# A change to a kernel

A Trainium2 kernel in raw Bass. Each change is traced through the code before it is run; then its result is given, and at the end why.

## The inputs

From the reference program:

~~~python
D_MODEL = 1024
BATCH = 1
SEQ = 256
DEPTH = 1
MEM_LEN = 256
RMS_EPS = 1e-6
SB_HEADS = 16
SB_HEAD_DIM = 64
SB_WIDTH = SB_HEADS * SB_HEAD_DIM
SB_BLOCK = 128
SSM_EXPAND = 2
SSM_INNER = SSM_EXPAND * D_MODEL
SSM_HEAD_DIM = 64
SSM_HEADS = SSM_INNER // SSM_HEAD_DIM
SSM_GROUPS = 4
SSM_STATE = 128
SSM_CONV = 4
SSM_CHUNK = 128
SSM_CONV_DIM = SSM_INNER + 2 * SSM_GROUPS * SSM_STATE
XA_HEADS = 4
XA_HEAD_DIM = D_MODEL // XA_HEADS
FFN_HIDDEN = ((8 * D_MODEL + 767) // 768) * 256
IN_SIZES = (SB_WIDTH, SB_WIDTH, SB_WIDTH, SSM_INNER, SSM_CONV_DIM, SSM_HEADS, D_MODEL, D_MODEL)
IN_WIDTH = 3 * SB_WIDTH + SSM_INNER + SSM_CONV_DIM + SSM_HEADS + 2 * D_MODEL
DEPTH_2 = 2
N_MIXERS = 3
HEAD_DIM = 64
N_MIX_HEADS = 12
MIX_WIDTH = N_MIX_HEADS * HEAD_DIM
N_MEM_HEADS = 4
MEM_WIDTH = N_MEM_HEADS * HEAD_DIM
OUT_WIDTH = MIX_WIDTH + MEM_WIDTH
Q_BLOCK = 128
MLA_Q_RANK = 256
MLA_KV_RANK = 128
MLA_NOPE_DIM = 64
MLA_ROPE_DIM = 32
MLA_V_DIM = 64
ROPE_THETA = 10000.0
def setup_inputs(seed=0):
    out = dict(first_inputs(seed))
    for name, value in second_inputs(seed + 1).items():
        if name != "x":
            out[name + "_2"] = value
    return out
def setup_inputs(seed=0):
    import zlib
    import numpy as np
    out = dict(_drawn_inputs(seed))
    spreads = {}
    factors = {'conv_b': 5.692,
     'g_ssm_norm': 3.977,
     'g_post_mix': 3.158,
     'g_pre_xa': 4.147,
     'g_mem': 2.731,
     'g_post_xa': 3.94,
     'g_pre_ffn': 3.745,
     'g_post_ffn': 5.345,
     'norm_mix_2': 3.481,
     'mem_norm_2': 8.0,
     'mem_q_gain_2': 8.0,
     'mem_k_gain_2': 8.0,
     'fox_q_gain_2': 8.0,
     'fox_k_gain_2': 8.0,
     'mla_qa_norm_2': 8.0,
     'mla_kva_norm_2': 5.242,
     'mla_q_gain_2': 8.0,
     'mla_k_gain_2': 8.0,
     'ffn_conv_b_2': 8.0}
    for name, (base, spread) in spreads.items():
        noise = np.random.default_rng([zlib.crc32(name.encode()), seed]).standard_normal(out[name].shape)
        drawn = base * np.exp(spread * noise) if base else spread * noise
        out[name] = jnp.asarray(drawn.astype(out[name].dtype))
    for name, factor in factors.items():
        out[name] = (out[name] * factor).astype(out[name].dtype)
    return out
~~~

## The kernel

This version passes the check below. Parts that the changes do not touch are left out, as marked.

~~~python
from contextlib import ExitStack
import math
import concourse.bass as bass
from concourse import mybir
F32 = mybir.dt.float32
F32R = mybir.dt.float32r
I32 = mybir.dt.int32
ALU = mybir.AluOpType
ACT = mybir.ActivationFunctionType
AX = mybir.AxisListType.X
P = 128
SEQ = 256
MT = SEQ // P
D = 1024
KD = D // P
# ... lines 16 to 26 left out
FFN = 2816
FT = FFN // P
# ... lines 29 to 65 left out
class Signal:
# ... lines 67 to 70 left out
    def at(self, *key):
        assert key not in self.counts, (self.name, key)
        self.n += 1
        self.counts[key] = self.n * self.unit
        return self.sem, self.unit
    def by(self, *key):
        return self.sem, self.unit if self.known is None else self.known[key]
class Kernel:
# ... lines 79 to 84 left out
    def memory(self):
        nc = self.nc
        self.top = -(-nc.sbuf_base // 64) * 64
# ... lines 88 to 94 stand in the diff
        y_lo_at = self.top - 8 * KD * SEQ
        self.res = self.sb("res", [P, MT, D])
        self.ident, self.ones, self.upto, self.beyond, self.neg_from, self.neg_ones, self.strict, self.causal = (
            self.sb(name, [P, P]) for name in ("ident", "ones", "upto", "beyond", "neg_from", "neg_ones", "strict", "causal"))
        self.half_neg = self.sb("half_neg", [P, 64])
        self.cols = self.sb("cols", [P, 5 * P])
        self.small = self.sb("small", [P, 16])
        self.diag_at = self.top
        self.diag = self.sb("diag", [P, 2, MT, P])
        self.squares = self.sb("squares", [P, 16])
        self.parts = self.sb("norm_parts", [P, 20])
        self.head_cols = self.sb("head_cols", [P, 16])
        self.bcast = self.sb("bcast", [P, 4, 32])
        self.inv_freq = self.sb("inv_freq", [P, 16])
        self.pos_i = self.sb("pos_i", [P, MT], I32)
# ... lines 110 to 113 left out
        self.psum_a, self.psum_b, self.psum_c = (
            self.ctx.enter_context(nc.psum_tensor(n, [P, w], F32)) for n, w in (("psum_a", 1024), ("psum_b", 1024), ("psum_c", 2048)))
# ... lines 116 to 126 left out
        at = self.top
# ... lines 128 to 150 left out
        self.hid = [self.put(n, [P, 2, SEQ], o, F32R) for n, o in (("ffn_hidden_hi", at), ("ffn_hidden_lo", at + 2048))]
        self.pre = self.put("ffn_pre", [P, 2, 2, SEQ], at + 4096)
        self.h32 = self.put("ffn_h32", [P, 2, SEQ], at + 8192)
# ... lines 154 to 159 stand in the diff
        self.fm = self.put("fox_memory_q", [P, MT, MEM_W], at + 18528)
        self.qk_t = self.put("fox_qk_t", [P, 2, 2, SEQ], at + 20576)
        self.fprob = self.put("fox_prob", [P, 2, 2, 512], at + 24672)
# ... lines 163 to 168 left out
        self.k_mem_t = self.put("memory_k_t", [P, 2, SEQ], at + 38496)
# ... lines 170 to 173 left out
        self.k_mem_rows = self.put("memory_k_rows", [P, MT, MEM_W], y_lo_at + half)
# ... lines 175 to 194 left out
    def sb(self, name, shape, dt=F32):
        tensor = self.nc.alloc_sbuf_tensor_at(name, shape, dt, offset=self.top)
        self.top += -(-4 * math.prod(shape[1:]) // 32) * 32
        return tensor
    def put(self, name, shape, offset, dt=F32):
        return self.nc.alloc_sbuf_tensor_at(name, shape, dt, offset=offset)
    def weights(self):
# ... lines 202 to 210 left out
        def halves(unit, mat, col, n=512, k0=0, first=0):
# ... lines 212 to 216 left out
        def ffn(tag, gu, dn):
# ... lines 218 to 265 left out
        for layer in range(2):
# ... lines 267 to 277 left out
        self.bank = {name: (self.psum_a, self.psum_b)[j % 2] for j, (name, _) in enumerate(UNITS)}
# ... lines 279 to 282 left out
        self.before = {name: UNITS[j - 2] for j, (name, _) in enumerate(UNITS) if j >= 2}
        self.col_of, at = {}, 0
# ... lines 285 to 289 left out
    def semaphores(self, known):
        def new(name, unit=1):
            s = Signal(self.nc, self.ctx, name, known, unit)
            self.signals.append(s)
            return s
# ... lines 295 to 311 left out
        self.dt_act, self.dt_dve, self.conv_act, self.conv_dve, self.conv_silu, self.xs_turned, self.xs_act, self.xs_dve = (
            new(n) for n in ("dt_act", "dt_dve", "conv_act", "conv_dve", "conv_silu", "xs_turned", "xs_act", "xs_dve"))
        self.cum_made, self.cum_exp = new("cum_made"), new("cum_exp")
        (self.ssd_rows, self.ssd_cb, self.ssd_bt, self.ssd_bn, self.ssd_xc, self.ssd_xd, self.ssd_cbm, self.ssd_state, self.ssd_state_in,
         self.ssd_off, self.ssd_skip, self.ssd_late, self.ssd_kept, self.ssd_seg, self.ssd_exp, self.ssd_decay, self.ssd_own,
         self.ssd_y) = (new("ssd_" + n) for n in (
             "rows", "cb", "bt", "bn", "xc", "xd", "cbm", "state", "state_in", "off", "skip", "late", "kept", "seg", "exp", "decay",
             "own", "y"))
        self.z_tanh, self.z_read, self.z_gated, self.z_sq, self.z_mean, self.z_root, self.z_norm, self.z_turned, self.z_hi, self.z_lo = (
            new("z_" + n) for n in ("tanh", "read", "gated", "sq", "mean", "root", "norm", "turned", "hi", "lo"))
        self.gate_made = new("gate_made")
        self.merge_made, self.merge_hi, self.merge_lo = (new("merge_" + n) for n in ("made", "hi", "lo"))
        self.rot_step, self.rot_made = new("rot_step"), new("rot_made")
        self.qk_in_v, self.rope_step_pool = new("sm_qk_in_v"), new("hd_rope_pool")
        (self.qk_turned, self.qk_in, self.scored, self.masked, self.peaked, self.peak_in, self.exped, self.inverse, self.normed,
# ... lines 327 to 334 stand in the diff
             "copy_act", "copy_dve", "sq", "sum", "mean", "root", "gate", "gate_act", "cum", "cum_hi", "cum_lo", "rope", "scaled", "p_in_v",
             "k_mem_turned", "k_mem_in", "fox_consts"))
        self.lat_sq, self.lat_mean, self.lat_root, self.k_r_in, self.q_rope_in, self.k_rope_in, self.up_made, self.up_act, self.up_dve, self.extra_in = (
            new(n) for n in ("lat_sq", "lat_mean", "lat_root", "k_r_in", "q_rope_in", "k_rope_in", "up_made", "up_act", "up_dve", "extra_in"))
# ... lines 339 to 352 left out
def tiles_of(x, c):
    return x.rearrange("p (c t) -> p c t", c=c)
def sync_program(k):
    sp = k.nc.sync
    for m, c in PARTS:
        sp.dma_start(k.res[:, m, part(c)], k.ins["x"][0, m * P:(m + 1) * P, part(c)]).then_inc(*k.x_in[m, c].at("x"))
    for p, (key, parts) in enumerate(k.pieces):
# ... lines 360 to 365 left out
def act_split(k, n=2):
    act = k.nc.scalar
    for p in range(k.act_split_at, min(k.act_split_at + n, len(k.pieces))):
        (key, parts), s = k.pieces[p], p % SLOTS
        size = parts[0][1] * parts[0][2]
        act.wait_ge(*k.arrived[s].by(*key, parts[-1][0]))
        if p >= SLOTS:
            act.wait_ge(*k.used.by(*k.pieces[p - SLOTS][0]))
        act.activation(k.w_hi[:, s, 0:size], k.raw[:, s, 0:size], ACT.Copy).then_inc(*k.rounded.at(*key))
    k.act_split_at += n
def dve_split(k, n=2):
    dve = k.nc.vector
    for p in range(k.dve_split_at, min(k.dve_split_at + n, len(k.pieces))):
        (key, parts), s = k.pieces[p], p % SLOTS
        size = parts[0][1] * parts[0][2]
        dve.wait_ge(*k.rounded.by(*key))
# ... lines 382 to 396 stand in the diff
    key, parts = k.pieces[p]
    n = parts[0][1] * parts[0][2] // 2
    return key, parts[-1][0], p % SLOTS, slice(n * h, n * h + n)
def act_split_half(k, h):
    act = k.nc.scalar
    key, last, s, at = half_of(k, k.act_split_at, h)
# ... lines 403 to 408 left out
    key, _, s, at = half_of(k, k.dve_split_at, h)
# ... lines 410 to 413 left out
def three(k, out_ap, l, r, start, stop):
    pe = k.nc.tensor
    pe.matmul(out_ap, l[0], r[0], start=start, stop=False, skip_group_check=True)
    pe.matmul(out_ap, l[0], r[1], start=False, stop=False, skip_group_check=True)
    return pe.matmul(out_ap, l[1], r[0], start=False, stop=stop, skip_group_check=True)
# ... lines 419 to 423 left out
    before, engines = k.before.get(unit, ("", ""))
# ... lines 425 to 429 left out
    pe, ps = k.nc.tensor, k.bank[unit]
# ... lines 431 to 433 left out
        for kt in range(4):
# ... lines 435 to 445 left out
def pe_natural_half(k, ps, key, act_in, n, half, after=None):
# ... lines 447 to 449 left out
    for kt in range(4):
# ... lines 451 to 460 left out
def act_copy_out(k, unit, dst, scale=1.0):
    act, ps = k.nc.scalar, k.bank[unit]
    act.wait_ge(*k.used.by(unit, 1))
    act.activation(dst, tiles_of(ps[:, 0:512], dst.shape[1]), ACT.Copy, scale=scale).then_inc(*k.out_act.at(unit))
def dve_copy_out(k, unit, dst, scale=1.0):
    dve, ps = k.nc.vector, k.bank[unit]
    dve.wait_ge(*k.used.by(unit, 1))
    dve.tensor_scalar(dst, tiles_of(ps[:, 512:1024], dst.shape[1]), scale, None, ALU.mult).then_inc(*k.out_dve.at(unit))
def act_norm(k, tag, src, which=0):
    at = 8 + 4 * which
    k.nc.scalar.activation(k.junk_rows[:, 0, :], src[:, 0, :], ACT.Square, accum_out=k.squares[:, at:at + 1]).then_inc(*k.norm_sq_act.at(tag))
def dve_norm_sums(k, tag, src, which=0):
    dve, at = k.nc.vector, 8 + 4 * which
# ... lines 474 to 480 left out
    pool, at = k.nc.gpsimd, 8 + 4 * which
# ... lines 482 to 484 left out
    dve, at = k.nc.vector, 8 + 4 * which
    dve.wait_ge(*k.norm_root.by(tag))
    dve.tensor_scalar(k.normed_rows[:, 1, :], src[:, 1, :], k.squares[:, at + 3:at + 4], None, ALU.mult).then_inc(*k.scaled_dve.at(tag))
def act_norm_scale(k, tag, src, which=0):
    act, at = k.nc.scalar, 8 + 4 * which
    act.wait_ge(*k.norm_root.by(tag))
    act.activation(k.normed_rows[:, 0, :], src[:, 0, :], ACT.Copy, scale=k.squares[:, at + 2:at + 3]).then_inc(*k.scaled_act.at(tag))
# ... lines 492 to 498 left out
        ps = quarter(k, j)
# ... lines 500 to 504 left out
def pe_turn_by(k, tag, src, diagonal, kd):
    pe = k.nc.tensor
    for j in range(kd):
        ps = quarter(k, j)
        for m in range(MT):
            mm = pe.matmul(ps[:, m * P:(m + 1) * P], src[:, m, j * P:(j + 1) * P], diagonal[:, m, :], start=m == 0, stop=True,
                           skip_group_check=True)
        mm.then_inc(*k.turned.at(tag, j))
def act_turn(k, tag, dst, gain, kd=KD, k_to=0, halves=()):
    act = k.nc.scalar
    for j in range(kd):
# ... lines 516 to 518 left out
        act.activation(dst[0][:, k_to + j, :], quarter(k, j), ACT.Copy,
                       scale=k.cols[:, gain + j:gain + j + 1]).then_inc(*k.hi_made.at(tag, j))
# ... lines 521 to 528 left out
def part(c):
# ... lines 530 to 555 left out
def act_norm_scales(k, tag):
    act = k.nc.scalar
    act.wait_ge(*k.norm_root.by(tag, 1))
    act.activation(k.normed_rows[:, 1, 512:1024], k.res[:, 1, 512:1024], ACT.Copy, scale=k.parts[:, 9:10]).then_inc(*k.scaled_act.at(tag))
def pe_turn_parts(k, tag, whole=True):
# ... lines 561 to 565 left out
    for j in range(4):
        pe.transpose(quarter(k, j)[:, P:2 * P], k.normed_rows[:, 1, j * P:(j + 1) * P], k.ident[:]).then_inc(*k.turned.at(tag, j))
# ... lines 568 to 630 left out
    act.activation(ps[1], ps[1], ACT.Square, accum_out=sums[1]).then_inc(*k.out_act.at(unit))
# ... lines 632 to 682 left out
        for at in range(0, P, ROPE):
# ... lines 684 to 707 left out
        mm = pe.transpose(ps[:, j * P:j * P + n], k.stage[0:n, j, :], k.ident[0:n, 0:n])
# ... lines 709 to 727 left out
        mm = pe.matmul(z[:, b, SEQ:384], k.k_t[r, j, P:SEQ], k.q_t[r, j, P:SEQ], start=False, stop=False, skip_group_check=True)
# ... lines 729 to 736 left out
        mm = pe.matmul(z[:, b, SEQ:384], k.neg_from[:], L[:, SEQ:384], start=False, stop=True, skip_group_check=True)
# ... lines 738 to 750 left out
def act_stick_softplus(k, j):
# ... lines 752 to 755 left out
    act.activation(L, L, ACT.Ln, bias=1.0).then_inc(*k.stick_ln.at(j))
# ... lines 757 to 812 left out
    pe, ps = k.nc.tensor, k.bank["att0"]
    pe.wait_ge(*k.split.by("att0", 1))
    w = piece_of(k, ("att0", 1), 4, 512)
    for kt in range(4):
# ... lines 817 to 868 left out
def act_gate_out(k, c):
    act, ps = k.nc.scalar, k.bank[f"ga{c}"]
    act.wait_ge(*k.used.by(f"ga{c}", 1))
    act.activation(k.merged[:, 4 * c:4 * c + 2, :], tiles_of(ps[:, 0:512], 2), ACT.Copy)
    act.activation(k.merged[:, 4 * c + 2:4 * c + 4, :], tiles_of(ps[:, 512:1024], 2), ACT.Copy).then_inc(*k.out_act.at(f"ga{c}"))
# ... lines 874 to 879 left out
def act_gate(k, unit, dst, c):
    act, ps = k.nc.scalar, k.bank[unit]
    act.wait_ge(*k.used.by(unit, 1))
    act.activation(dst[:, 4 * c:4 * c + 2, :], tiles_of(ps[:, 0:512], 2), ACT.Sigmoid)
    act.activation(dst[:, 4 * c + 2:4 * c + 4, :], tiles_of(ps[:, 512:1024], 2), ACT.Sigmoid).then_inc(*k.out_act.at(unit))
def dve_att(k, c):
    unit = f"att{c}"
    dve, ps = k.nc.vector, k.bank[unit]
# ... lines 888 to 893 left out
def act_dt(k):
# ... lines 895 to 901 left out
    act.activation(tmp, tmp, ACT.Ln, bias=1.0).then_inc(*k.dt_act.at("ln"))
def dve_dt(k):
    dve, ps = k.nc.vector, k.bank["dt"]
# ... lines 905 to 918 left out
    at = k.col_of[name] + tap * (XBC // P) + j
    return k.cols[:, at:at + 1]
def act_conv_first(k, unit, u, tile):
    act, ps = k.nc.scalar, k.bank[unit]
    act.wait_ge(*k.used.by(unit, 1))
    for j in range(4):
        t = act.activation(k.conv[:, u, j, :], ps[:, j * SEQ:(j + 1) * SEQ], ACT.Identity,
                           scale=conv_col(k, "conv_w", 3, tile + j), bias=conv_col(k, "conv_b", 0, tile + j))
        if j % 2:
            t.then_inc(*k.conv_act.at(unit, j // 2))
def act_conv_silu(k, unit, u, dst):
    act = k.nc.scalar
    for half in range(2):
        act.wait_ge(*k.out_dve.by(unit) if half else k.conv_dve.by(unit, 0, 3))
        act.activation(dst[:, 2 * half:2 * half + 2, :], k.conv[:, u, 2 * half:2 * half + 2, :], ACT.Silu).then_inc(*k.conv_silu.at(unit, half))
def dve_conv(k, unit, u, tile):
    dve, ps = k.nc.vector, k.bank[unit]
# ... lines 936 to 966 left out
def pe_cum(k):
# ... lines 968 to 971 left out
    pe.matmul(k.psum_c[:, 64:96], k.beyond[:], adt[:, 0, :], start=False, stop=True, skip_group_check=True).then_inc(*k.cum_made.at())
# ... lines 973 to 990 left out
        ps = k.bank[unit]
# ... lines 992 to 1025 left out
def pe_ssd_scores(k, g):
# ... lines 1027 to 1034 left out
    for c in range(MT):
        mm = pe.matmul(cb[:, P * c:P * c + P], k.b_t[:, g, P * c:P * c + P], k.c_t[:, g, P * c:P * c + P], start=c == 0, stop=True,
                       skip_group_check=True)
    mm.then_inc(*k.ssd_cb.at(g))
    pe.transpose(k.psum_b[:, 0:P], k.b_t[:, g, 0:P], k.ident[:]).then_inc(*k.ssd_bt.at(g))
# ... lines 1040 to 1045 left out
def pe_ssd_off(k, g):
# ... lines 1047 to 1049 left out
    pe.matmul(k.psum_b[:, 512:512 + GW], k.c_t[:, g, P:SEQ], k.state[:, :], start=True, stop=True).then_inc(*k.ssd_off.at(g))
def act_ssd_bn(k, g):
    act = k.nc.scalar
    act.wait_ge(*k.ssd_bt.by(g))
    act.activation(k.b_n[:, g % 2, :], k.psum_b[:, 0:P], ACT.Copy).then_inc(*k.ssd_bn.at(g))
def act_ssd_state(k, g):
# ... lines 1056 to 1059 left out
    act.activation(k.state[:, :], k.psum_b[:, 0:GW], ACT.Copy).then_inc(*k.ssd_state_in.at(g))
# ... lines 1061 to 1136 left out
        at = 512 * c + (4 * q + h) * SSM_HD
        mm = pe.matmul(k.psum_c[:, at:at + SSM_HD], k.rows[:, g % 2, 2 * c + q, h, :], k.xc[:, g % 2, c, 4 * q + h, :],
                       start=q == 0 and h == 0, stop=True, skip_group_check=True)
# ... lines 1140 to 1267 left out
def act_z_tanh(k, g):
# ... lines 1269 to 1272 left out
    for m in range(MT):
        act.activation(k.gated[:, u, m, :], k.bank[unit][:, 512 * m:512 * m + 512], ACT.Tanh, scale=0.5).then_inc(*k.z_tanh.at(g, m))
# ... lines 1275 to 1320 left out
    at = k.col_of["g_ssm_norm"] + g * 4 + j
    return [y[:, g * 4 + j, :] for y in k.Y], k.psum_c[:, 1024 * (g % 2) + j * SEQ:1024 * (g % 2) + (j + 1) * SEQ], k.cols[:, at:at + 1]
def act_z_turn(k, g):
    act = k.nc.scalar
    act.wait_ge(*k.z_turned.by(g))
    for j in range(4):
        (hi, _), src, gain = z_part(k, g, j)
        act.activation(hi, src, ACT.Copy, scale=gain).then_inc(*k.z_hi.at(g, j))
def dve_z_turn(k, g):
    dve = k.nc.vector
    for bank in range(2):
# ... lines 1332 to 1344 left out
        for kt in range(4):
# ... lines 1346 to 1349 left out
def dve_ssm_merge(k, c):
# ... lines 1351 to 1353 left out
    for j in range(2):
# ... lines 1355 to 1361 left out
        dve.tensor_tensor(k.X[1][:, tiles, :], g, k.X[0][:, tiles, :].bitcast(F32), ALU.subtract).then_inc(*k.merge_lo.at(c, j))
def act_ssm_merge(k, c):
    act = k.nc.scalar
    for j in range(2):
        tiles = slice(4 * c + 2 * j, 4 * c + 2 * j + 2)
        act.wait_ge(*k.merge_made.by(c, j, "sum"))
        act.activation(k.X[0][:, tiles, :], k.gate_s[:, tiles, :], ACT.Copy).then_inc(*k.merge_hi.at(c, j))
# ... lines 1369 to 1386 left out
        for part in two_pi:
# ... lines 1388 to 1411 left out
    for m, (lo, hi) in enumerate(row_parts(causal)):
# ... lines 1413 to 1419 left out
    for m, (lo, hi) in enumerate(row_parts(causal)):
        act.activation(prob[:, b, lo:hi], sc[:, lo:hi], ACT.Exp, bias=peak[:, b, m:m + 1],
                       accum_out=total[:, b, m:m + 1]).then_inc(*k.exped.at(i, b, m))
def dve_normalize(k, i, b, prob, total, causal):
# ... lines 1424 to 1427 left out
    for m, (lo, hi) in enumerate(row_parts(causal)):
        dve.tensor_scalar(prob[:, b, lo:hi], prob[:, b, lo:hi], total[:, b, m:m + 1], None, ALU.mult).then_inc(*k.normed.at(i, b, m))
def pe_turn_prob(k, i, b, prob, causal):
    pe, ps = k.nc.tensor, k.psum_c[:, 512 * b:512 * b + 512]
    pe.wait_ge(*k.normed.by(i, b, 1))
    for j, at in enumerate([0, P, SEQ] if causal else [0, SEQ, P, SEQ + P]):
        mm = pe.transpose(ps[:, j * P:(j + 1) * P], prob[:, b, at:at + P], k.ident[:])
# ... lines 1435 to 1447 left out
    pe, ps = k.nc.tensor, k.bank[unit]
    pe.wait_ge(*k.split.by(unit, half))
    w = piece_of(k, (unit, half), 4, 512)
    for kt in range(4):
# ... lines 1452 to 1478 left out
    pe, key = k.nc.tensor, ("xa", i)
# ... lines 1480 to 1515 left out
    kt = 4 * i + 2 * b
# ... lines 1517 to 1520 left out
        key = ("xa", i)
# ... lines 1522 to 1534 left out
def act_cross_out(k, i):
    act, key = k.nc.scalar, ("xa", i)
    for b in range(2):
        (hi, _), o = cross_out(k, i, b)
        act.wait_ge(*k.weighed.by(key, b))
        act.activation(hi, o, ACT.Copy).then_inc(*k.o_hi.at(key, b))
def dve_cross(k):
    for i in range(XA_HEADS // 2):
        key = ("xa", i)
# ... lines 1544 to 1553 left out
def dve_cross_out(k, i):
    dve, key = k.nc.vector, ("xa", i)
    for b in range(2):
        (hi, lo), o = cross_out(k, i, b)
        dve.wait_ge(*k.o_hi.by(key, b))
        dve.tensor_tensor(lo, o, hi.bitcast(F32), ALU.subtract).then_inc(*k.o_lo.at(key, b))
def ffn_ps(k, h):
    return (k.psum_a, k.psum_b)[h % 2]
def act_ffn_clear(k, tag):
    act = k.nc.scalar
    act.preload_act_table_set("silu_and_others")
    act.activation(k.zero[:], k.ones[:], ACT.Copy, scale=0.0).then_inc(*k.ffn_clear.at(tag))
def pe_ffn_clear(k, tag, norm):
    pe = k.nc.tensor
    pe.wait_ge(*k.ffn_clear.by(tag))
    pe.wait_ge(*k.lo_made.by(norm, KD - 1))
    for bank in range(4):
        mm = pe.matmul(k.psum_c[:, 512 * bank:512 * bank + 512], k.zero[:], k.X[0][:, 0:2, :].rearrange("p k t -> p (k t)"),
# ... lines 1572 to 1588 stand in the diff
    pe.wait_ge(*k.split.by(*key))
    w = [x[:, 0, :] for x in piece_of(k, key, 1, D)]
    pe.wait_ge(*k.ffn_lo.by(tag, h))
    for m in range(MT):
        for n in range(2):
            mm = three(k, k.psum_c[:, D * m + 512 * n:D * m + 512 * n + 512], [x[:, u, m * P:(m + 1) * P] for x in k.hid],
                       [x[:, 512 * n:512 * n + 512] for x in w], False, True)
            if h == FT - 1 and (m, n) != (1, 1):
                mm.then_inc(*k.part_made.at(tag, m, n))
    mm.then_inc(*k.used.at(*key))
def ffn_col(k, name, layer, tap, j, h):
    at = k.col_of[name] + (layer * 6 + tap * 2 + j if name == "ffn_conv_w_2" else layer * 2 + j) * FT + h
    return k.cols[:, at:at + 1]
# ... lines 1602 to 1637 stand in the diff
def pool_hidden(k, tag, h):
    pool, u = k.nc.gpsimd, h % 2
    pool.wait_ge(*k.ffn_h.by(tag, h))
    if h >= 2:
        pool.wait_ge(*k.used.by(tag, "dn", h - 2))
    pool.tensor_copy(k.hid[0][:, u, :], k.h32[:, u, :]).then_inc(*k.ffn_hi.at(tag, h))
def pe_ffn(k, tag, norm):
    pe_gate_up(k, tag, 0, norm)
    pe_ffn_clear(k, tag, norm)
    for h in range(1, FT):
        if tag == "ffn" and h == 4:
            pe_memory_keys(k)
        pe_gate_up(k, tag, h)
        if h < FT - 2:
            pe_down(k, tag, h - 1)
    for h in range(FT - 3, FT):
# ... lines 1654 to 1678 stand in the diff
            pool_memory_norm(k)
        pool_hidden(k, tag, h)
def act_head_sums(k, key, squares, x):
# ... lines 1682 to 1694 left out
def dve_out(k, layer):
    dve = k.nc.vector
    for m, c in PARTS:
        dve.wait_ge(*(k.used.by("out", layer, c, 0) if m else k.part_made.by("out", layer, m, c)))
        r = k.res[:, m, part(c)]
        dve.tensor_tensor(r, (k.psum_a, k.psum_b)[c][:, 512 * m:512 * m + 512], r, ALU.add).then_inc(*k.res_added.at("out", layer, m, c))
# ... lines 1701 to 1703 left out
        key = ("out", layer, c, 0)
        mm = three(k, (k.psum_a, k.psum_b)[c][:, 512 * m:512 * m + 512], [y[:, kt, m * P:(m + 1) * P] for y in k.Y],
                   [x[:, kt, :] for x in piece_of(k, key, 4, 512)], False, True)
        mm.then_inc(*(k.used.at(*key) if m else k.part_made.at("out", layer, m, c)))
def act_memory_norm(k):
# ... lines 1709 to 1716 left out
    act.activation(k.sel[:, :], k.ones[:, 0:HEADS], ACT.Copy, scale=0.0).then_inc(*k.fox_consts.at("clear"))
    act.wait_ge(*k.fox_consts.by("clear"))
    for at in (0, 32, 64, 96):
        t = act.activation(k.sel[at:at + HEADS, :], k.ident[at:at + HEADS, at:at + HEADS], ACT.Copy)
# ... lines 1721 to 1725 left out
def pool_memory_norm(k):
# ... lines 1727 to 1729 left out
    for m in range(MT):
        pool.tensor_tensor(split_heads(k.k_mem_rows[:, m, :], HD), split_heads(k.memory_kv[:, m, 0:MEM_W], HD),
                           k.memory_rstd[:, m, :].unsqueeze(2).to_broadcast([P, MEM_HEADS, HD]), ALU.mult).then_inc(*k.rows_scaled.at("mem_k", m))
def pe_memory_keys(k):
    pe = k.nc.tensor
    pe.wait_ge(*k.rows_scaled.by("mem_k", MT - 1))
    for j in range(2):
        for m in range(MT):
            at = 512 + SEQ * j + P * m
            mm = pe.transpose(k.psum_b[:, at:at + P], k.k_mem_rows[:, m, P * j:P * j + P], k.ident[:])
    mm.then_inc(*k.k_mem_turned.at())
def act_memory_keys(k):
    k.nc.scalar.wait_ge(*k.k_mem_turned.by())
    k.nc.scalar.activation(k.k_mem_t[:, :, :], tiles_of(k.psum_b[:, 512:1024], 2), ACT.Copy).then_inc(*k.k_mem_in.at())
def fox_rows(k, unit):
    if unit == "fmq":
        return k.fm, MEM_W, 3
    g = int(unit[2])
    return k.fq[:, :, g, :], 512, g
def act_fox_rows(k, unit, m):
    act, ps = k.nc.scalar, k.bank[unit]
# ... lines 1751 to 1759 left out
    dve, ps = k.nc.vector, k.bank[unit]
# ... lines 1761 to 1765 left out
    _, n, at = fox_rows(k, unit)
# ... lines 1767 to 1775 left out
    dst, n, at = fox_rows(k, unit)
# ... lines 1777 to 1792 left out
def act_fox_gate(k):
# ... lines 1794 to 1797 left out
    act.activation(tmp, tmp, ACT.Ln, bias=1.0).then_inc(*k.fox_gate_act.at("ln"))
# ... lines 1799 to 1816 left out
def pe_fox_cum(k):
    pe, ps, logf = k.nc.tensor, fox_turn_bank(k), k.gate[:, 0, :, :]
# ... lines 1819 to 1821 left out
    pe.matmul(ps[0:HEADS, P:SEQ], logf[:, 1, :], k.upto[:], start=False, stop=True, skip_group_check=True).then_inc(*k.fox_cum.at())
def act_fox_cum(k):
    act = k.nc.scalar
    act.activation(k.cum_rows[:, 0:P], k.ones[:, :], ACT.Copy, scale=0.0)
    act.activation(k.cum_rows[:, P:SEQ], k.ones[:, :], ACT.Copy, scale=0.0).then_inc(*k.fox_cum_hi.at("clear"))
    act.wait_ge(*k.fox_cum.by())
    act.wait_ge(*k.fox_cum_hi.by("clear"))
    for at in (0, 64):
# ... lines 1830 to 1834 left out
    for at in (32, 96):
# ... lines 1836 to 1842 left out
        self.key = ("fox", n)
        self.before = ("fox", n - 1)
# ... lines 1845 to 1866 left out
    pe, x, ps = k.nc.tensor, FoxPair(k, n), fox_turn_bank(k)
# ... lines 1868 to 1876 left out
def act_fox_turn(k, n):
    act, x = k.nc.scalar, FoxPair(k, n)
    act.wait_ge(*k.qk_turned.by(x.key))
    act.activation(x.queries, fox_turn_bank(k)[:, 0:SEQ], ACT.Copy, scale=x.gain).then_inc(*k.qk_in.at(x.key))
def dve_fox_turn(k, n):
    dve, x = k.nc.vector, FoxPair(k, n)
    dve.wait_ge(*k.qk_in.by(x.key))
    if x.memory:
        dve.wait_ge(*k.k_mem_in.by())
# ... lines 1886 to 1888 left out
def pe_fox_scores(k, n):
# ... lines 1890 to 1894 left out
    for m, (lo, hi) in enumerate(x.parts):
        for b in range(2):
            r = slice(64 * b, 64 * b + 64)
            mm = pe.matmul(x.score[b][:, lo:hi], x.queries[r, P * m:P * m + P], x.keys[r, 0:hi - lo], start=m == 0, stop=x.memory,
                           skip_group_check=True)
# ... lines 1900 to 1903 left out
    for lo, hi in x.parts:
# ... lines 1905 to 1909 left out
        for at in (0, SEQ):
            mm = pe.matmul(x.score[b][:, at:at + P], k.ident_r[:], k.causal_r[:], start=False, stop=True, skip_group_check=True)
        mm.then_inc(*k.scored.at(x.key, b))
def dve_fox_peaks(k, n):
    dve, x = k.nc.vector, FoxPair(k, n)
    for b in range(2):
        dve.wait_ge(*k.scored.by(x.key, b))
        for m, (lo, hi) in enumerate(x.parts):
            dve.tensor_reduce(k.fpeak[:, x.u, b, m:m + 1], x.score[b][:, lo:hi], AX, ALU.max, negate=True).then_inc(*k.peak_in.at(x.key, b, m))
# ... lines 1919 to 1924 left out
        for m, (lo, hi) in enumerate(x.parts):
            act.activation(x.prob[:, b, lo:hi], x.score[b][:, lo:hi], ACT.Exp, bias=k.fpeak[:, x.u, b, m:m + 1],
                           accum_out=k.ftotal[:, x.u, b, m:m + 1]).then_inc(*k.exped.at(x.key, b, m))
def dve_fox_normalize(k, n, pair=FoxPair):
    dve, x = k.nc.vector, pair(k, n)
    for b in range(2):
# ... lines 1931 to 1934 left out
        for m, (lo, hi) in enumerate(x.parts):
            dve.tensor_scalar(x.prob[:, b, lo:hi], x.prob[:, b, lo:hi], total[:, m:m + 1], None, ALU.mult).then_inc(*k.normed.at(x.key, b, m))
# ... lines 1937 to 1940 left out
        for j, at in enumerate([0, SEQ, P, SEQ + P] if x.memory else [0, P, SEQ]):
# ... lines 1942 to 1988 left out
def natural_tiles(k, ps, key, act_in, n, k0, nk, first, count, rounds=False, after=None):
# ... lines 1990 to 1993 left out
    for kt in range(nk):
# ... lines 1995 to 2006 left out
def pe_fox(k):
# ... lines 2008 to 2013 left out
    pe.wait_ge(*k.k_mem_in.by())
# ... lines 2015 to 2138 left out
def dve_fox(k):
# ... lines 2140 to 2165 left out
    dve_fox_normalize(k, 2)
    dve_fox_sums(k, "fu1")
# ... lines 2168 to 2203 stand in the diff
    dve_split(k, 1)
    dve_fox_turn_prob(k, 6)
    dve_fox_turn(k, 7)
# ... lines 2207 to 2217 stand in the diff
        pool_fox_rows(k, unit)
def lat_squares(k, m, at, n):
    return k.lat_sq_rows[:, m, at:at + n]
def act_lat_squares(k):
    act, ps, sums = k.nc.scalar, k.bank["mla0"], k.squares[:, 0:4]
    act.wait_ge(*k.used.by("mla0", 1))
    for j, (at, n) in enumerate(((0, Q_RANK), (Q_RANK, KV_RANK))):
# ... lines 2225 to 2228 left out
    at = Q_RANK + KV_RANK
# ... lines 2230 to 2243 left out
    act, ps, root = k.nc.scalar, k.bank["mla0"], k.squares[:, 4:8]
    act.wait_ge(*k.lat_root.by())
    for j, (at, n) in enumerate(((0, Q_RANK), (Q_RANK, KV_RANK))):
# ... lines 2247 to 2249 left out
    dve, ps, root = k.nc.vector, k.bank["mla0"], k.squares[:, 4:8]
    dve.wait_ge(*k.lat_root.by())
    for j, (at, n) in enumerate(((0, Q_RANK), (Q_RANK, KV_RANK))):
# ... lines 2253 to 2264 left out
def act_lat_hi(k, j):
    act, gain = k.nc.scalar, k.col_of["mla_qa_norm_2"] + j
    act.wait_ge(*k.turned.by("lat", j))
    act.activation(k.Y[0][:, KD + j, :], lat_turn_bank(k, j), ACT.Copy, scale=k.cols[:, gain:gain + 1]).then_inc(
# ... lines 2269 to 2302 left out
        for x, y, at, op in ((tmp[0], tmp[1], 0, ALU.subtract), (tmp[2], tmp[3], 16, ALU.add)):
# ... lines 2304 to 2308 left out
    ps = k.psum_a[:, :].rearrange("p (m n) -> p m n", m=MT)[:, :, 0:4 * QK]
# ... lines 2310 to 2370 left out
    act, ps = k.nc.scalar, k.psum_b
# ... lines 2372 to 2386 left out
        self.key = ("mla", n)
        self.before = ("mla", n - 1)
# ... lines 2389 to 2412 left out
    pe, ps = k.nc.tensor, fox_turn_bank(k)
    pe.wait_ge(*k.q_rope_in.by(g))
    pe.wait_ge(*k.k_rope_in.by(g))
    before = ("mla", 2 * g + 1)
# ... lines 2417 to 2423 left out
def act_lat_rope(k, g):
    act = k.nc.scalar
    act.wait_ge(*k.qk_turned.by("mla", "rope", g))
    act.activation(k.lat_rope_t[:, g % 2, 0, :], fox_turn_bank(k)[:, 0:SEQ], ACT.Copy, scale=k.head_cols[:, 13:14]).then_inc(
# ... lines 2428 to 2433 left out
    pe, x, ps = k.nc.tensor, LatPair(k, n), fox_turn_bank(k)
# ... lines 2435 to 2450 left out
def act_lat_turn_pair(k, n):
    act, x = k.nc.scalar, LatPair(k, n)
    act.wait_ge(*k.qk_turned.by(x.key))
    act.activation(x.queries, fox_turn_bank(k)[:, 0:SEQ], ACT.Copy, scale=x.gain).then_inc(*k.qk_in.at(x.key))
# ... lines 2455 to 2458 left out
def pe_lat_scores(k, n):
# ... lines 2460 to 2466 left out
    for m, (lo, hi) in enumerate(x.parts):
        for b in range(2):
            r = slice(64 * b, 64 * b + 64)
            mm = pe.matmul(x.score[b][:, lo:hi], x.queries[r, P * m:P * m + P], x.keys[r, 0:hi - lo], start=m == 0, stop=x.memory,
                           skip_group_check=True)
# ... lines 2472 to 2475 left out
    for m, (lo, hi) in enumerate(x.parts):
        for b in range(2):
            r = slice(64 * b + 32 * x.j, 64 * b + 32 * x.j + 32)
            pe.matmul(x.score[b][:, lo:hi], x.rope[0][r, P * m:P * m + P], x.rope[1][r, 0:hi - lo], start=False, stop=False,
                      skip_group_check=True)
    for b in range(2):
        for at in (0, SEQ):
# ... lines 2483 to 2489 left out
        for m, (lo, hi) in enumerate(x.parts):
# ... lines 2491 to 2502 left out
        for m, (lo, hi) in enumerate(x.parts):
# ... lines 2504 to 2533 left out
    pe, ps = k.nc.tensor, (k.psum_a, k.psum_b)[c]
# ... lines 2535 to 2538 left out
    key = ("out", 1, c, half)
# ... lines 2540 to 2653 left out
def dve_mla(k):
# ... lines 2655 to 2658 left out
    dve_split(k, 1)
    dve_rope_keys(k)
    dve_lat_memory(k)
# ... lines 2662 to 2673 stand in the diff
    dve_up_keys(k, 0)
    dve_fox_normalize(k, 1, LatPair)
    dve_lat_rope(k, 0)
    dve_fox_turn_prob(k, 1, LatPair)
    dve_lat_turn_pair(k, 2)
    dve_up_queries(k, 1)
# ... lines 2680 to 2730 stand in the diff
    pool_lat_root(k)
    pool_head_root(k, "mla_mem", k.mem_rstd[:, :, :])
    for g in range(3):
# ... lines 2734 to 2737 left out
def tensor_program(k):
    pe, A, B = k.nc.tensor, k.psum_a, k.psum_b
    pe.wait_ge(*k.first_rows.by("g_pre_mix", 0))
    pe.wait_ge(*k.masks.by("ident"))
# ... lines 2742 to 2746 left out
        pe_turned(k, unit, k.X, after="mix" if unit == "q0" else None, in_halves=unit == "q0")
# ... lines 2748 to 2801 left out
def scalar_program(k):
# ... lines 2803 to 2915 left out
    for m, c in PARTS:
        act.wait_ge(*k.res_added.by("ffn1", m, c))
        act.dma_start(k.out[0, m * P:(m + 1) * P, part(c)], k.res[:, m, part(c)]).then_inc(*k.stored.at(m, c))
    act.wait_ge(*k.stored.by(MT - 1, 1))
def vector_program(k):
# ... lines 2921 to 2942 left out
    for c, a, b in GAIN_PRODUCTS:
        dve.tensor_tensor(k.head_cols[:, c:c + 1], k.head_cols[:, a:a + 1], k.head_cols[:, b:b + 1],
                          ALU.mult).then_inc(*k.scaled_gains.at(c, "both"))
# ... lines 2946 to 3023 left out
    dve.wait_ge(*k.gain_in.by("ffn"))
# ... lines 3025 to 3040 left out
def gpsimd_program(k):
# ... lines 3042 to 3057 left out
    pool.dma_start(k.ffn_gain[:, :], ins["g_post_ffn"][0].partition_broadcast(P)).then_inc(*k.gain_in.at("ffn"))
# ... lines 3059 to 3089 left out
~~~

## The check

Each version is built for the chip and then run in the instruction-level simulator with its race detector on. The run must end, and the outputs must be finite and agree with the reference within bounds. A version can fail by a data race, a semaphore race, a deadlock, NaN or inf, wrong values, a read of memory that it has not written, or a refusal by the build. The simulator fills memory that was never written with NaN and refuses most reads of bytes that still belong to an earlier tile.

## Change 1, to the kernel above

~~~diff
--- before.py
+++ after.py
@@ -88,7 +88,8 @@
         self.raw = self.sb("raw", [P, SLOTS, PIECE])
         self.w_hi = self.sb("w_hi", [P, SLOTS, PIECE], F32R)
         self.w_lo = self.sb("w_lo", [P, SLOTS, PIECE], F32R)
-        self.X = [self.sb(n, [P, KD, SEQ], F32R) for n in ("x_hi", "x_lo")]
+        self.X_both = self.sb("x", [P, 2, KD, SEQ], F32R)
+        self.X = [self.X_both[:, part, :, :] for part in range(2)]
         x_lo_at = self.top - 4 * KD * SEQ
         y_hi_at = self.top
         self.Y = [self.sb(n, [P, 2 * KD, SEQ], F32R) for n in ("y_hi", "y_lo")]
@@ -154,6 +155,7 @@
         self.zero = self.put("ffn_zero", [P, P], at + 10240, F32R)
         self.ffn_out = self.put("ffn_out", [P, MT, D], at + 10752)
         self.ffn_gain = self.put("ffn_gain", [P, D], at + 18944)
+        self.both = self.put("ffn_both", [P, 2, 2, SEQ], at + 23040)
         self.fq = self.put("fox_rows", [P, MT, 3, 512], at)
         self.fv = self.put("fox_values", [P, MT, 512], at + 12288)
         self.ft = self.put("fox_tail", [P, MT, FOX_TAIL], at + 16384)
@@ -327,8 +329,9 @@
          self.p_turned, self.p_in, self.weighed, self.o_hi, self.o_lo) = (new("sm_" + n) for n in (
              "qk_turned", "qk_in", "scored", "masked", "peaked", "peak_in", "exped", "inverse", "normed", "p_turned", "p_in", "weighed",
              "o_hi", "o_lo"))
-        (self.ffn_clear, self.ffn_zero, self.ffn_pre, self.ffn_tap, self.ffn_silu, self.ffn_free, self.ffn_h, self.ffn_hi, self.ffn_lo) = (
-            new("ffn_" + n) for n in ("clear", "zeroed", "pre", "tap", "silu", "free", "h", "hi", "lo"))
+        (self.ffn_clear, self.ffn_zero, self.ffn_copy, self.ffn_both, self.ffn_pre, self.ffn_tap, self.ffn_silu, self.ffn_free, self.ffn_h, self.ffn_hi,
+         self.ffn_lo) = (
+            new("ffn_" + n) for n in ("clear", "zeroed", "copy", "both", "pre", "tap", "silu", "free", "h", "hi", "lo"))
         (self.head_copy_act, self.head_copy_dve, self.head_sq, self.head_sum, self.head_mean, self.head_root, self.fox_gate, self.fox_gate_act,
          self.fox_cum, self.fox_cum_hi, self.fox_cum_lo, self.rope_step, self.rows_scaled, self.p_in_v, self.k_mem_turned, self.k_mem_in,
          self.fox_consts) = (new("hd_" + n) for n in (
@@ -382,15 +385,15 @@
         dve.tensor_tensor(k.w_lo[:, s, 0:size], k.raw[:, s, 0:size], k.w_hi[:, s, 0:size].bitcast(F32),
                           ALU.subtract).then_inc(*k.split.at(*key))
     k.dve_split_at += n
-def dve_split_third(k, j):
+def dve_split_part(k, j, of):
     dve, s = k.nc.vector, k.dve_split_at % SLOTS
     key, parts = k.pieces[k.dve_split_at]
     n = parts[0][1] * parts[0][2]
-    at = slice(n * j // 3, n * (j + 1) // 3)
+    at = slice(n * j // of, n * (j + 1) // of)
     if j == 0:
         dve.wait_ge(*k.rounded.by(*key))
     t = dve.tensor_tensor(k.w_lo[:, s, at], k.raw[:, s, at], k.w_hi[:, s, at].bitcast(F32), ALU.subtract)
-    if j == 2:
+    if j == of - 1:
         t.then_inc(*k.split.at(*key))
         k.dve_split_at += 1
 def half_of(k, p, h):
@@ -1572,17 +1575,19 @@
                        start=True, stop=False, skip_group_check=True)
     mm.then_inc(*k.ffn_zero.at(tag))
 def pe_gate_up(k, tag, h, after=None):
-    pe, ps, key = k.nc.tensor, ffn_ps(k, h)[:, 0:512], (tag, "gu", h)
+    pe, ps, key = k.nc.tensor, ffn_ps(k, h), (tag, "gu", h)
     pe.wait_ge(*k.split.by(*key))
     w = piece_of(k, key, KD, SEQ)
     if h >= 2:
-        pe.wait_ge(*(k.ffn_h if tag == "ffn" else k.ffn_free).by(tag, h - 2))
+        pe.wait_ge(*k.ffn_both.by(tag, h - 2, 1))
     for kt in range(KD):
         if after:
             pe.wait_ge(*k.lo_made.by(after, kt))
         for j in range(2):
-            mm = three(k, ps[:, j * SEQ:(j + 1) * SEQ], [x[:, kt, j * P:(j + 1) * P] for x in w], [x[:, kt, :] for x in k.X],
-                       kt == 0 and j == 0, kt == KD - 1)
+            hi, lo = (x[:, kt, j * P:(j + 1) * P] for x in w)
+            pe.matmul(ps[:, 512 * j:512 * j + 512].rearrange("p (n t) -> p n t", n=2), hi, k.X_both[:, :, kt, :], start=kt == 0,
+                      stop=False, skip_group_check=True)
+            mm = pe.matmul(ps[:, 512 * j:512 * j + SEQ], lo, k.X[0][:, kt, :], start=False, stop=kt == KD - 1, skip_group_check=True)
     mm.then_inc(*k.used.at(*key))
 def pe_down(k, tag, h):
     pe, u, key = k.nc.tensor, h % 2, (tag, "dn", h)
@@ -1602,36 +1607,49 @@
 def act_hidden(k, tag, h, layer):
     act, u, ps = k.nc.scalar, h % 2, ffn_ps(k, h)
     act.wait_ge(*k.used.by(tag, "gu", h))
-    if layer is None:
-        if h >= 2:
-            act.wait_ge(*k.ffn_h.by(tag, h - 2))
-        act.activation(k.pre[:, u, 0, :], ps[:, 0:SEQ], ACT.Silu).then_inc(*k.ffn_pre.at(tag, h))
-        return
     if h >= 2:
         act.wait_ge(*k.ffn_h.by(tag, h - 2))
     for j in range(2):
-        t = act.activation(k.pre[:, u, j, :], ps[:, j * SEQ:(j + 1) * SEQ], ACT.Identity,
+        act.activation(k.both[:, u, j, :], ps[:, 512 * j + SEQ:512 * j + 512], ACT.Copy).then_inc(*k.ffn_copy.at(tag, h, j))
+    if layer is None:
+        act.wait_ge(*k.ffn_both.by(tag, h, 0))
+        act.activation(k.pre[:, u, 0, :], k.both[:, u, 0, :], ACT.Silu).then_inc(*k.ffn_pre.at(tag, h))
+        return
+    for j in range(2):
+        act.wait_ge(*k.ffn_both.by(tag, h, j))
+        t = act.activation(k.pre[:, u, j, :], k.both[:, u, j, :], ACT.Identity,
                            scale=ffn_col(k, "ffn_conv_w_2", layer, 2, j, h), bias=ffn_col(k, "ffn_conv_b_2", layer, 0, j, h))
     t.then_inc(*k.ffn_pre.at(tag, h))
     act.wait_ge(*k.ffn_free.by(tag, h))
     act.activation(k.pre[:, u, 0, :], k.pre[:, u, 0, :], ACT.Silu).then_inc(*k.ffn_silu.at(tag, h))
 def dve_hidden(k, tag, h, layer):
     dve, u, ps = k.nc.vector, h % 2, ffn_ps(k, h)
+    halves = h not in (FT - 3, FT - 1)
+    for j in range(2):
+        dve.wait_ge(*k.ffn_copy.by(tag, h, j))
+        dve.tensor_tensor(k.both[:, u, j, :], ps[:, 512 * j:512 * j + SEQ], k.both[:, u, j, :], ALU.add).then_inc(*k.ffn_both.at(tag, h, j))
+    if halves:
+        dve_split_part(k, 0, 2)
     dve.wait_ge(*k.ffn_pre.by(tag, h))
     if layer is None:
-        dve.tensor_tensor(k.h32[:, u, :], ps[:, SEQ:2 * SEQ], k.pre[:, u, 0, :], ALU.mult).then_inc(*k.ffn_h.at(tag, h))
+        dve.wait_ge(*k.ffn_both.by(tag, h, 1))
+        dve.tensor_tensor(k.h32[:, u, :], k.both[:, u, 1, :], k.pre[:, u, 0, :], ALU.mult).then_inc(*k.ffn_h.at(tag, h))
     else:
         for d in (1, 2):
             for j in range(2):
-                t = dve.scalar_tensor_tensor(out=k.pre[:, u, j, d:], in0=ps[:, j * SEQ:(j + 1) * SEQ - d],
+                t = dve.scalar_tensor_tensor(out=k.pre[:, u, j, d:], in0=k.both[:, u, j, :SEQ - d],
                                              scalar=ffn_col(k, "ffn_conv_w_2", layer, 2 - d, j, h), in1=k.pre[:, u, j, d:],
                                              op0=ALU.mult, op1=ALU.add)
             if d == 1:
                 t.then_inc(*k.ffn_tap.at(tag, h))
                 dve.wait_ge(*k.ffn_tap.by(tag, h))
         t.then_inc(*k.ffn_free.at(tag, h))
+        if halves:
+            dve_split_part(k, 1, 2)
         dve.wait_ge(*k.ffn_silu.by(tag, h))
         dve.tensor_tensor(k.h32[:, u, :], k.pre[:, u, 0, :], k.pre[:, u, 1, :], ALU.mult).then_inc(*k.ffn_h.at(tag, h))
+    if halves and layer is None:
+        dve_split_part(k, 1, 2)
     dve.wait_ge(*k.ffn_hi.by(tag, h))
     dve.wait_ge(*k.ffn_h.by(tag, h))
     dve.tensor_tensor(k.hid[1][:, u, :], k.h32[:, u, :], k.hid[0][:, u, :].bitcast(F32), ALU.subtract).then_inc(*k.ffn_lo.at(tag, h))
@@ -1654,25 +1672,21 @@
         pe_down(k, tag, h)
 def act_ffn(k, tag, layer):
     act_ffn_clear(k, tag)
-    act_split(k, 1)
-    act_hidden(k, tag, 0, layer)
-    for h in range(1, FT):
+    for h in range(FT):
         if layer is None and h == 2:
             act_memory_norm(k)
         if layer is None and h == 6:
             act_memory_keys(k)
         act_split(k, 2 if h < FT - 1 else 1)
         act_hidden(k, tag, h, layer)
-    act_split(k, 1)
 def dve_ffn(k, tag, layer):
     dve_split(k, 1)
-    dve_hidden(k, tag, 0, layer)
-    for h in range(1, FT):
+    for h in range(FT):
         if layer is None and h == 2:
             dve_memory_norm(k)
-        dve_split(k, 2 if h < FT - 1 else 1)
         dve_hidden(k, tag, h, layer)
-    dve_split(k, 1)
+        if h < FT - 1:
+            dve_split(k, 1 if h != FT - 3 else 2)
 def pool_ffn(k, tag):
     for h in range(FT):
         if tag == "ffn" and h == 2:
@@ -2168,36 +2182,36 @@
     dve_split(k, 1)
     dve_fox_turn_prob(k, 2)
     dve_fox_turn(k, 3)
-    dve_split_third(k, 0)
+    dve_split_part(k, 0, 3)
     dve_fox_out(k, 2)
-    dve_split_third(k, 1)
-    dve_split_third(k, 2)
+    dve_split_part(k, 1, 3)
+    dve_split_part(k, 2, 3)
     dve_fox_peaks(k, 3)
     dve_fox_normalize(k, 3)
-    dve_split_third(k, 0)
-    dve_split_third(k, 1)
+    dve_split_part(k, 0, 3)
+    dve_split_part(k, 1, 3)
     dve_fox_turn_prob(k, 3)
     dve_fox_turn(k, 4)
     dve_fox_rows(k, "fu2")
     dve_fox_out(k, 3)
-    dve_split_third(k, 2)
+    dve_split_part(k, 2, 3)
     dve_fox_peaks(k, 4)
     dve_fox_normalize(k, 4)
     dve_fox_sums(k, "fu2")
-    dve_split_third(k, 0)
+    dve_split_part(k, 0, 3)
     dve_fox_turn_prob(k, 4)
     dve_fox_turn(k, 5)
-    dve_split_third(k, 1)
-    dve_split_third(k, 2)
+    dve_split_part(k, 1, 3)
+    dve_split_part(k, 2, 3)
     dve_fox_values(k, "fv0", k.fv, 512)
     dve_fox_out(k, 4)
     dve_fox_peaks(k, 5)
     dve_fox_normalize(k, 5)
-    dve_split_third(k, 0)
+    dve_split_part(k, 0, 3)
     dve_fox_turn_prob(k, 5)
     dve_fox_turn(k, 6)
-    dve_split_third(k, 1)
-    dve_split_third(k, 2)
+    dve_split_part(k, 1, 3)
+    dve_split_part(k, 2, 3)
     dve_fox_out(k, 5)
     dve_fox_peaks(k, 6)
     dve_fox_normalize(k, 6)
@@ -2207,11 +2221,11 @@
     dve_fox_out(k, 6)
     dve_fox_peaks(k, 7)
     dve_fox_normalize(k, 7)
-    dve_split_third(k, 0)
+    dve_split_part(k, 0, 3)
     dve_fox_turn_prob(k, 7)
-    dve_split_third(k, 1)
+    dve_split_part(k, 1, 3)
     dve_fox_out(k, 7)
-    dve_split_third(k, 2)
+    dve_split_part(k, 2, 3)
     dve_split(k, 1)
 def pool_fox(k):
     for unit in ("fmq", "fu0", "fu1", "fu2"):
@@ -2662,12 +2676,12 @@
     dve_lat_lo(k, 0)
     dve_lat_lo(k, 1)
     dve_lat_lo(k, 2)
-    dve_split_third(k, 0)
+    dve_split_part(k, 0, 3)
     dve_lat_peaks(k, 0)
     dve_fox_normalize(k, 0, LatPair)
     dve_up_queries(k, 0)
     dve_fox_turn_prob(k, 0, LatPair)
-    dve_split_third(k, 1)
+    dve_split_part(k, 1, 3)
     dve_up_means(k, 0)
     dve_fox_out(k, 0, LatPair)
     dve_lat_peaks(k, 1)
@@ -2680,51 +2694,51 @@
     dve_up_means(k, 1)
     dve_fox_out(k, 1, LatPair)
     dve_lat_peaks(k, 2)
-    dve_split_third(k, 2)
+    dve_split_part(k, 2, 3)
     dve_up_keys(k, 1)
     dve_fox_normalize(k, 2, LatPair)
     dve_fox_turn_prob(k, 2, LatPair)
     dve_lat_turn_pair(k, 3)
-    dve_split_third(k, 0)
+    dve_split_part(k, 0, 3)
     dve_up_queries(k, 2)
     dve_up_means(k, 2)
     dve_fox_out(k, 2, LatPair)
-    dve_split_third(k, 1)
+    dve_split_part(k, 1, 3)
     dve_lat_peaks(k, 3)
     dve_fox_normalize(k, 3, LatPair)
     dve_lat_rope(k, 1)
     dve_up_keys(k, 2)
     dve_fox_turn_prob(k, 3, LatPair)
     dve_lat_turn_pair(k, 4)
-    dve_split_third(k, 2)
+    dve_split_part(k, 2, 3)
     dve_fox_out(k, 3, LatPair)
-    dve_split_third(k, 0)
+    dve_split_part(k, 0, 3)
     dve_lat_peaks(k, 4)
     dve_fox_normalize(k, 4, LatPair)
-    dve_split_third(k, 1)
+    dve_split_part(k, 1, 3)
     dve_fox_turn_prob(k, 4, LatPair)
     dve_lat_turn_pair(k, 5)
-    dve_split_third(k, 2)
+    dve_split_part(k, 2, 3)
     dve_fox_out(k, 4, LatPair)
-    dve_split_third(k, 0)
+    dve_split_part(k, 0, 3)
     dve_lat_peaks(k, 5)
     dve_fox_normalize(k, 5, LatPair)
     dve_lat_rope(k, 2)
     dve_fox_turn_prob(k, 5, LatPair)
     dve_lat_turn_pair(k, 6)
-    dve_split_third(k, 1)
+    dve_split_part(k, 1, 3)
     dve_fox_out(k, 5, LatPair)
-    dve_split_third(k, 2)
+    dve_split_part(k, 2, 3)
     dve_lat_peaks(k, 6)
     dve_fox_normalize(k, 6, LatPair)
     dve_fox_turn_prob(k, 6, LatPair)
     dve_lat_turn_pair(k, 7)
-    dve_split_third(k, 0)
+    dve_split_part(k, 0, 3)
     dve_fox_out(k, 6, LatPair)
-    dve_split_third(k, 1)
+    dve_split_part(k, 1, 3)
     dve_lat_peaks(k, 7)
     dve_fox_normalize(k, 7, LatPair)
-    dve_split_third(k, 2)
+    dve_split_part(k, 2, 3)
     dve_fox_turn_prob(k, 7, LatPair)
     dve_fox_out(k, 7, LatPair)
 def pool_mla(k):
~~~

### Trace

1. The diff, hunk by hunk.
 - `memory`: `x_hi` and `x_lo` become one tensor `X_both` [P,2,8,256]. `X` is two slices of it.
 - `memory`: new `both` [P,2,2,256] at `at + 23040`.
 - `semaphores`: new `ffn_copy`, `ffn_both`.
 - `dve_split_third` becomes `dve_split_part(k, j, of)`. The fox and mla calls are renamed with `of`=3.
 - `pe_gate_up`: uses 1024 columns of psum_a or psum_b, two banks, where it used 0:512. One 512-wide matmul covers hi by X hi and lo, and a 256-wide one covers lo by X hi. The wait becomes `ffn_both(h-2, 1)`.
 - `act_hidden`, `dve_hidden`: copy the second half of each bank to `both`, add the first half, and work from `both`.
 - `act_ffn`, `dve_ffn`: piece splits are rescheduled.

2. `X_both` layout. Each part is 8*256*4 = 8192 bytes, the two adjacent as before. `x_lo_at = self.top - 4 * KD * SEQ` is top minus 8192, so it still names the lo part. The indexed uses such as `k.X[0][:, tiles, :].bitcast(F32)` have the same three dims on a slice. The addresses are unchanged.

3. Arithmetic of `pe_gate_up`. For kt=0, j=0, the output 0:512 viewed as [2,256] gets hi·Xhi and hi·Xlo, with start over bank 0. Then lo·Xhi adds on 0:256. For j=1 the same holds in 512:1024. The moving operand is 2*256 = 512 elements, one bank, which is the limit the Trainium skill gives per matmul. Start is set once per bank at kt=0, so neither j clears the other's bits. The last stop covers only the first half. Group checks are skipped by `skip_group_check=True`, and on the chip `last_mm` has no effect by the skill's PSUM page. The sum of the halves is the old three-term product.

4. Ordering of the new `both`. ACT copies [512j+256:512j+512] and increments `ffn_copy(h,j)`; DVE waits, adds the first half and increments `ffn_both(h,j)`; ACT waits for that before Silu or Identity. The taps of the second layer read `both` on DVE after `ffn_pre(h)`, which ACT raised after waiting on both `ffn_both` counts, so that read-after-write passes through a semaphore. In layer None there is an explicit `ffn_both(h,1)` wait. Reuse at h+2: ACT waits `ffn_h(h-2)`, raised after the DVE reads of that slot. PSUM reuse: `ffn_both(h-2,1)` comes after both ACT copies and both DVE adds. These hold for gate_up against its own readers.

5. Piece counts (FT=22). ACT old: 1+1+... gives 1 + 20*2 + 1 + 1 = 43. New: 21*2 + 1 = 43. DVE new: 1, plus 20 halved pieces (h other than 19 and 21), plus 20 singles and one pair, is 43. For h=0 DVE halves index 1, and ACT rounded indices 0 and 1 before `act_hidden(0)`. For h=10 it halves index 21, and ACT has rounded up to 21. After h=19, DVE takes 39 and 40; 40 is rounded by ACT at h=20 before its hidden work, which needs no later DVE work. At h=20 it halves 41, then takes 42, rounded at h=21. No cycle shows; the value of SLOTS and the piece order are in lines left out.

6. Space of `both`: 4096 bytes, so at+23040 to at+27136. It overlaps `fox_qk_t` (20576 to 24672) and `fox_prob` (from 24672), used by the fox phase after layer one's FFN. `ffn_gain` ends at 18944+4096 = 23040, exactly adjacent. `memory_k_t` starts at 38496. Some neighbouring placements are left out and are not judged.

7. Who else uses the newly taken banks, psum_a 512:1024 and psum_b 512:1024, inside the FFN? `pe_ffn` has `if tag == "ffn" and h == 4: pe_memory_keys(k)`, and that writes `at = 512 + SEQ * j + P * m` in psum_b: 512, 640, 768 and 896, the whole second bank. Formerly gate_up used only 0:512, so this bank was free. Now every odd h uses it.

8. The PE order is gate_up(3) into psum_b 0:1024, pe_down(2), pe_memory_keys, gate_up(4). Is the transpose into 512:1024 ordered after the readers of h=3? `pe_memory_keys` waits only on `rows_scaled.by("mem_k", MT - 1)`, which GpSimd raises at its h=2. pe_down(2) waits `ffn_lo(2)` and the split of its piece, both issued by DVE before `dve_hidden(3)`. The first wait covering h=3 readers is `ffn_both(3, 1)`, in gate_up(5), which is later. So the ACT copy of `ps[:, 768:1024]` and the DVE add of `ps[:, 512:768]` for h=3 have nothing ordering them before the PE writes of the same bytes.

9. The skill's PSUM page makes a TensorE write beside a VectorE or ScalarE read of one bank × quadrant a collision, and the addresses here coincide outright. PE program order gives no help, since the readers sit on other engines.

10. The other end: `act_memory_keys` runs in `act_ffn` at h == 6, after `act_hidden(5)`, which waited `used(gu, 5)`. By then gate_up(5) has started fresh groups in psum_b 512:1024; nothing makes it wait for `k_mem_in`. So `k_mem_t` receives up-projection partials, not transposed keys, on every schedule. The DVE/ACT readers of h=5 itself take right values. The fox memory pairs would then score against wrong keys.

11. Which fault is met first? The unordered access arises at h=3 to 4 and is seen by a race detector working on ordering, on every schedule. The lost keys come later. Step 10's corruption is certain but later, so it stands as the fallback if the detector saw the h=3 reads safely past.

12. Forecast: a data race on psum_b columns 512:1024 between `pe_memory_keys` and the h=3 reads in `act_hidden` and `dve_hidden`; with wrong values from the overwritten memory keys behind it.

Verdict before the run: it fails with a data race (chance of passing: 4 in 100).

### Result

The version failed with a data race.

~~~text
PsumBankConflict: PSUM bank conflict (core 0): Activation READ(psum_b) and the earlier PE WRITE(psum_b) both use PSUM bank 3, partitions 0-31, and nothing orders them: the earlier instruction is PE instruction #3561 and engine Activation is only synchronized with PE instructions through #3545.
Prior Instruction I-10198 :  PE Matmult out=[dt.float32@psum_b_set+896:[[1024, 128], [1, 128]]] in=[dt.float32@ident_56_set:[[128, 128], [1, 128]], dt.float32@memory_k_rows_134_set+384:[[512, 128], [1, 128]]] start_tensor_calc=True stop_tensor_calc=True is_transpose=True tile_size=(128, 128) tile_position=(0, 0)  update:S[hd_k_mem_turned]++1
Current Instruction I-1440 : ACT Activation out=[dt.float32@ffn_both_116_set+768:[[1024, 128], [1, 256]]] in=[dt.float32@psum_b_set+768:[[1024, 128], [1, 256]], 0, 1, 0] func=ActivationFunctionType.Copy  update:S[ffn_copy]++1
~~~

## Trying a fix

Step 8 found this: PE #3561, the transpose into psum_b+896, and the h=3 ACT copy from psum_b+768 share bank 3, and ACT is synchronized only through #3545. A repair must order both hand-overs, step 10's included; psum_a, psum_b and psum_c hold no free bank.

~~~diff
--- before.py
+++ after.py
@@ -1664,7 +1664,9 @@
     pe_ffn_clear(k, tag, norm)
     for h in range(1, FT):
+        if tag == "ffn" and h == 5:
+            k.nc.tensor.wait_ge(*k.k_mem_in.by())
+        pe_gate_up(k, tag, h)
         if tag == "ffn" and h == 4:
             pe_memory_keys(k)
-        pe_gate_up(k, tag, h)
         if h < FT - 2:
             pe_down(k, tag, h - 1)
@@ -1676,5 +1678,5 @@
         if layer is None and h == 2:
             act_memory_norm(k)
-        if layer is None and h == 6:
+        if layer is None and h == 5:
             act_memory_keys(k)
         act_split(k, 2 if h < FT - 1 else 1)
@@ -1747,4 +1749,5 @@
 def pe_memory_keys(k):
     pe = k.nc.tensor
+    pe.wait_ge(*k.ffn_both.by("ffn", 3, 1))
     pe.wait_ge(*k.rows_scaled.by("mem_k", MT - 1))
     for j in range(2):
~~~

The transposes follow both h=3 adds, and so both copies; gate_up(5) follows the key copy. ACT takes that copy before `act_hidden(5)`, so the new wait closes no cycle: the transposes need only gate_up(4) and `ffn_both(3, 1)`, which DVE raises before splitting further pieces. No count changes. The remaining risk is a fault this one hid, above all the placement of `both` against left-out tensors, or the piece schedule. Chance of passing: 85 in 100.

The patched version passed the check.

The run confirms that both hand-overs of psum_b 512:1024 are ordered, with right outputs; it tested the four edits (two waits, the moved gate_up call and the earlier key copy) only together, and not on a chip. It is a cure, and the wide matmul stays. Given up is overlap: PE waits for the h=3 adds and gate_up(5) for the key copy. After `pe_down(3)` the transposes would need no `ffn_both` wait. The forecast's "need only gate_up(4) and `ffn_both(3, 1)`" omits the `rows_scaled` wait.

## Why change 1 failed

The rule that decides the case comes from the check's message, in which a write and a read by two engines share one bank and nothing orders them, and from the Trainium skill's PSUM page: TensorE writing while ScalarE or VectorE reads one bank × quadrant raises an error and can return wrong data. Before the change, the slice `ffn_ps(k, h)[:, 0:512]` kept gate_up out of the keys' bank. A chip is exposed too, since the bytes themselves are replaced (not run).

The trace in hindsight. The trace's forecast was right. Step 8 decided it, with step 7 naming the shared bank.

Step 8, "The first wait covering h=3 readers is `ffn_both(3, 1)`, in gate_up(5)", is false. `pe_down(3)`, issued after gate_up(4), waits `ffn_lo(3)`, which follows both adds. It still comes after `pe_memory_keys`, so the finding stands.

Step 8's claim that the split of the down piece was issued "before `dve_hidden(3)`" rests on the piece order, which is left out.

The result settles the doubt of step 11 over which fault is met first. Step 10's lost keys were not seen in a run of their own. The patched version lacks that fault, since gate_up(5) waits `k_mem_in` and ACT copies the keys before `act_hidden(5)`.

To carry over. When a matmul's output grows into a PSUM bank it left free before, list every other writer and reader of that bank that can run beside it, and check both that earlier readers finish before the guest write and that the next group waits for the guest's reader.
